# Modulated transformer block with windowed and context attention, pooling, squared-ReLU MLP

A Trainium2 kernel in Tile, and a series of changes to it. Each change is traced through the code, then its result is given.

The kernel splits most fp32 matmul operands into a high F32R part and a low remainder, and forms products on PE from these parts into PSUM. Attention runs over 16 blocks and 4 key groups: queries and keys are transposed on PE, logits go to a three-bank tile `ps_s`, and softmax runs on DVE, ACT and GpSimd with the negated row maximum as bias. The MLP uses seven block products per pair in `ORDER`, writes its hidden planes to `hs_scr`, and then combines seven more products per output block. Tiles come from tagged pools with a fixed number of slots, and a slot is handed on when every access of its former tile is done. Semaphores follow from these accesses, and the PE order is the code order inside the manual schedules.

## The inputs

The reference program's inputs, by name, type and shape:

~~~text
x: float32 [1, 2048, 1024]
c: float32 [1, 1024]
ctx: float32 [1, 256, 1024]
c_ctx: float32 [1024]
w_ada: float32 [1, 1024, 6144]
b_ada: float32 [1, 6144]
w_in: float32 [1, 1024, 4096]
w_attn_branch: float32 [1, 1024, 1024]
w_pool: float32 [1, 4, 128, 256]
pool_scale: float32 [1, 1024]
attn_sink: float32 [1, 16]
w_out: float32 [1, 1024, 1024]
ln1_g: float32 [1, 1024]
ln1_b: float32 [1, 1024]
w_mlp_in: float32 [1, 1024, 4096]
w_mlp_out: float32 [1, 4096, 1024]
ln2_g: float32 [1, 1024]
ln2_b: float32 [1, 1024]
~~~

## The kernel

This version passes the check below. Parts that the changes do not touch are left out, as marked.

~~~python
import math
from contextlib import ExitStack
import numpy as np
import concourse.bass as bass
import concourse.tile as tile
from concourse import mybir
from concourse._compat import with_exitstack
F32 = mybir.dt.float32
F32R = mybir.dt.float32r
AF = mybir.ActivationFunctionType
ALU = mybir.AluOpType
PSUM = bass.MemoryType.PSUM
P = 128
D = 1024
T = 2048
KT = D // P
NB = T // P
CTX = 256
HD = 64
NG = 4
QG = 4
DFF = 4096
CH = 1024
UW = CH + 8
PW = CH + 16
ALPHA = 2.0 ** 0.25
EPS = 1e-6
NEG = -1e30
EXP_LN = "natural_log_exp_and_others"
# ... lines 30 to 34 left out
):
# ... lines 36 to 45 left out
    def sbuf(name, side="left"):
        return tc.tile_pool(name=name, bufs=1, side=side, reuse_waits="tile")
    def split(hi, lo, src, lo_eng=None, hi_eng=None):
        if hi_eng is None:
            act.copy(hi, src)
        else:
            hi_eng.tensor_copy(hi, src)
        (lo_eng or dve).tensor_tensor(lo, src, hi.bitcast(F32), ALU.subtract)
    def mm3(ps, stat, mov, first, last):
        (sh, sl), (mh, ml) = stat, mov
        pe.matmul(ps, sh, mh, start=first, stop=False)
        pe.matmul(ps, sh, ml, start=False, stop=False)
        pe.matmul(ps, sl, mh, start=False, stop=last)
    const = ctx.enter_context(sbuf("const"))
    ident = const.tile([P, P], F32, name="ident")
    mod = const.tile([P, 48, 2], F32, name="mod")
    badat = const.tile([P, 48], F32, name="badat")
    pscale = const.tile([P, KT], F32, name="pscale")
    invt = const.tile([P, 4, 16], F32, name="invt")
    eps = const.tile([P, 1], F32, name="eps")
    dve.memset(eps, EPS)
    cs = const.tile([P, KT, 2], F32, name="cs")
    act.preload_act_table_set(EXP_LN)
    def ln_stats(small, src, tag, st=None):
        if st is not None:
            return ln_root(small, st, tag)
        st = small.tile([P, 2, 6], F32, name="st", tag=f"st{tag}", bufs=3)
        for i in range(2):
            dve.bn_stats(st[:, i, :], src[:, i * 512:(i + 1) * 512])
        return ln_root(small, st, tag)
    def ln_root(small, st, tag):
        mv = small.tile([P, 8], F32, name="mv", tag=f"mv{tag}", bufs=4)
        dve.bn_aggr(mv[:, 0:2], st)
        act.activation(mv[:, 2:3], mv[:, 1:2], AF.Ln, bias=eps)
        act.activation(mv[:, 3:4], mv[:, 2:3], AF.Exp, scale=-0.5)
        dve.tensor_scalar(mv[:, 4:5], mv[:, 1:2], EPS, None, ALU.add)
        dve.scalar_tensor_tensor(mv[:, 5:6], mv[:, 3:4], mv[:, 3:4], mv[:, 4:5], op0=ALU.mult, op1=ALU.mult)
        dve.tensor_scalar(mv[:, 6:7], mv[:, 5:6], -0.5, 1.5, ALU.mult, ALU.add)
        dve.tensor_tensor(mv[:, 7:8], mv[:, 3:4], mv[:, 6:7], ALU.mult)
        return mv[:, 0:1], mv[:, 7:8]
    p1 = ExitStack()
    big = p1.enter_context(sbuf("p1big"))
    psb = p1.enter_context(tc.tile_pool(name="psb", bufs=1, space=PSUM, reuse_waits="tile"))
# ... lines 89 to 92 left out
    RA = (rp, "a", 8)
    def raw_tile(shape):
        return rp.tile(shape, F32, name="raw", tag="raw", bufs=2)
    def slot(where, i, shape, dt, name):
        pl, tag, n = where
        return pl.tile(shape, dt, name=name, tag=f"{tag}{i}", bufs=n)
    def ps512(name, tag="misc", bufs=1):
        return psb.tile([P, 512], F32, name=name, tag=tag, bufs=bufs)
    wk = [(rp.tile([P, 4, 512], F32R, name="wkh", tag="raw", bufs=2), wkp.tile([P, 4, 512], F32R, name=f"wkl{h}"))
          for h in range(2)]
    krh = big.tile([P, NG, 6 * P], F32R, name="krh")
    krl = big.tile([P, NG, 6 * P], F32R, name="krl")
    vring = big.tile([P, 4, NG, 2, HD], F32R, name="vring")
    kch = big.tile([P, NG, CTX], F32R, name="kch")
    kcl = big.tile([P, NG, CTX], F32R, name="kcl")
    vctx = big.tile([P, 2, NG, 2, HD], F32R, name="vctx")
    mask = big.tile([P, 1408], F32, name="mask")
    sinkt = big.tile([P, 16], F32, name="sinkt")
    nsink = big.tile([P, 16], F32, name="nsink")
    start = ExitStack()
    spw = start.enter_context(sbuf("start"))
    pst = start.enter_context(tc.tile_pool(name="pst", bufs=1, space=PSUM, reuse_waits="tile"))
    w_ada_r = w_ada.rearrange("(k p) n -> p k n", p=P)
    w_in_r = w_in.rearrange("(k p) n -> p k n", p=P)
    def load_x(src, r0, pl=None):
        t = (pl or big).tile([P, D], F32, name="xt", tag="x", bufs=3 if pl else 1)
        sp.dma_start(t, src[r0:r0 + P, :])
        return t
    def ada_load(c):
        ws = []
        for h in range(4):
            w = slot(RA, h % 2 if c < 3 else 1, [P, 2, 512], F32, "adaw")
            sp.dma_start(w, w_ada_r[:, 2 * h:2 * h + 2, c * 512:(c + 1) * 512])
            ws.append(w)
        return ws
    def ada_use(c, ws):
# ... lines 129 to 131 left out
        row = big.tile([P, 512], F32, name="row", tag="q", bufs=4)
# ... lines 133 to 140 left out
    def wk_load(d0, h):
        w = spw.tile([P, 4, 256], F32, name="wraw", tag="wraw", bufs=2)
        sp.dma_start(w, w_in_r[:, 4 * h:4 * h + 4, 1024 + d0:1280 + d0])
        split(*(t[:, :, d0:d0 + 256] for t in wk[h]), w)
    def wq_load(k):
        w = spw.tile([P, 1024], F32, name="wraw", tag="wraw", bufs=2)
        sp.dma_start(w, w_in_r[:, k, 0:1024])
        hl = [slot(RA, i, [P, 1024], F32R, f"wq{i}") for i in range(2)]
        split(*hl, w, pool if k < 6 else None)
        wq.append(hl)
    ct = big.tile([P, KT, 2], F32, name="ct", tag="q", bufs=4)
# ... lines 152 to 168 left out
    sg = big.tile([P, KT, 2], F32, name="sg", tag="q", bufs=4)
# ... lines 170 to 176 left out
    def normalise(xt):
        mu, rs = ln_stats(big, xt, "x")
        dve.tensor_scalar(xt, xt, mu, rs, ALU.subtract, ALU.mult)
    class MakeU:
        def __init__(self, xt, col, spill, pl=None, lo_eng=pool, ps=("misc", 1), act_h=()):
            self.xt, self.col, self.spill, self.pl, self.lo_eng, self.ps, self.act_h = xt, col, spill, pl, lo_eng, ps, act_h
            self.parts, self.u = [], []
        def turn(self, h):
            uh = (self.pl or big).tile([P, 4, P], F32R, name="uh", tag="uh", bufs=5 if self.pl else 3)
            ul = (self.pl or big).tile([P, 4, P], F32R, name="ul", tag="ul", bufs=5 if self.pl else 3)
            u = big.tile([P, 4, P], F32, name="u", tag="u", bufs=2)
# ... lines 188 to 203 left out
        def part(self, h):
            (uh, ul), u = self.parts[h], self.u[h]
            for k in range(0, 4, 2):
                self.lo_eng.tensor_tensor(ul[:, k:k + 2], u[:, k:k + 2], uh[:, k:k + 2].bitcast(F32), ALU.subtract)
    def proj_step(ps, u, k, c0):
        uh, ul = (t[:, k % 4, :] for t in u[k // 4])
        wh, wl = (t[:, c0:c0 + 512] for t in wq[k]) if c0 < 1024 else (t[:, k % 4, :] for t in wk[k // 4])
        pe.matmul(ps, uh, wh, start=k == 0, stop=False)
        pe.matmul(ps, uh, wl, start=False, stop=False)
        pe.matmul(ps, ul, wh, start=False, stop=k == KT - 1)
    def proj_units(name, u, c0, finish, alloc=None):
        box = []
        def step(k):
            if k == 0:
                box.append(alloc() if alloc else ps512(name, "proj"))
            proj_step(box[0], u(), k, c0)
            if k == KT - 1:
                finish(box[0])
        return [lambda k=k: step(k) for k in range(KT)]
    def rope(src, rt, dup=None):
        n = src.shape[1] // HD
        t1 = big.tile([P, 256], F32, name="t1", tag="rt1", bufs=1)
        t2 = big.tile([P, 256], F32, name="t2", tag="rt2", bufs=1)
# ... lines 227 to 240 left out
    def put_kt(dst, kd):
        pt = ps512("ps_kt")
        for g in range(NG):
            pe.transpose(pt[:, g * P:(g + 1) * P], kd[:, g].rearrange("p a d -> p (a d)"), ident)
        v = pt.rearrange("p (g t) -> p g t", g=NG)
        for h, l in dst:
            split(h, l, v)
    def put_v(dst, ps):
        v = ps[:, 256:512].rearrange("p (g d) -> p g d", g=NG)
        split(dst[:, :, 0, :], dst[:, :, 1, :], v)
    def kdup():
        return big.tile([P, NG, 2, HD], F32, name="kd", tag="kd", bufs=1)
    rts, kds = {}, {}
    def kv_units(b, alloc=None):
        def finish(ps):
            ks = big.tile([P, 256], F32, name="ks", tag="ks", bufs=1)
            act.copy(ks, ps[:, 0:256])
            put_v(vring[:, b % 4], ps)
            rt = big.tile([P, P], F32, name="rt", tag="rt", bufs=2)
            sp.dma_start(rt, rope_in[b])
            rts[b] = rt
            kds[b] = kdup()
            rope(ks, rt, kds[b])
        return proj_units("ps_kv", lambda: us[b], 1024, finish, alloc)
    def k_store(b):
        pos = [b % 4 + 4, b % 4] if (b >= 4 and b % 4 < 2) else [b % 4]
        put_kt([(krh[:, :, q * P:(q + 1) * P], krl[:, :, q * P:(q + 1) * P]) for q in pos], kds.pop(b))
    qs = {}
    def q_units(b, h):
        def finish(ps):
            q = big.tile([P, 512], F32, name="qsb", tag="q", bufs=4)
            qs[b, h] = q
            act.copy(q, ps)
            for i in range(2):
                rope(q[:, i * 256:(i + 1) * 256], rts[b])
        return proj_units("ps_q", lambda: us[b], h * 512, finish)
    def run(units):
        for f in units:
            f()
    def load_block(b):
        if b < NB:
            xtiles[b] = load_x(x, b * P)
    mks = {}
    def u_begin(b):
        if b < NB:
            normalise(xtiles[b])
            mks[b] = MakeU(xtiles.pop(b), 0, b)
            us[b] = mks[b].parts
    def u_turn(b, h):
        if b < NB:
            mks[b].turn(h)
    def u_part(b, h):
        if b < NB:
            mks[b].part(h)
    xtiles = {}
    def ctx_units(i, m, alloc):
        def finish(ps):
            kd = kdup()
            act.copy(kd, ps[:, 0:256].rearrange("p (g d) -> p g d", g=NG).unsqueeze(2).broadcast_to([P, NG, 2, HD]))
            put_v(vctx[:, i], ps)
            put_kt([(kch[:, :, i * P:(i + 1) * P], kcl[:, :, i * P:(i + 1) * P])], kd)
        return proj_units("ps_ckv", lambda: m.parts, 1024, finish, alloc)
    def first(name, i):
        return lambda: pst.tile([P, 512], F32, name=name, tag=f"e{i}", bufs=1)
# ... lines 305 to 307 left out
    m4 = [MakeU(xc[0], 1, None, spw, dve, pt2), MakeU(xc[1], 1, None, spw, dve, pt2, (0, 1)),
          MakeU(x01[0], 0, 0, spw, dve, pt2), MakeU(x01[1], 0, 1, None, dve, pt2, (0, 1))]
    us = {0: m4[2].parts, 1: m4[3].parts}
    units = [ctx_units(0, m4[0], lambda: ps512("ps_ckv", "po")), ctx_units(1, m4[1], first("ps_ckv", 0)),
             kv_units(0, first("ps_kv", 1)), kv_units(1, first("ps_kv", 2))]
    for c in (0, 2):
# ... lines 314 to 319 left out
    for f in units:
        run(f[:4])
    for m, f in zip(m4, units):
        m.turn(1)
        m.part(1)
        run(f[4:])
    load_block(2)
    wq = []
    for k in range(KT):
        wq_load(k)
    k_store(0)
    run(q_units(0, 0))
    k_store(1)
    run(q_units(0, 1))
    start.close()
    at = ExitStack()
    ap_ = at.enter_context(sbuf("attn"))
    pss = at.enter_context(tc.tile_pool(name="pss", bufs=1, space=PSUM, reuse_waits="tile"))
    def keys(b):
        l = [] if b == 0 else [("r", b - 1)]
        r = [] if b == NB - 1 else [("r", b + 1)]
        return l + [("r", b)] + r + [("c", 0), ("c", 1)]
    def q_part(b, g):
        pq = ps512("ps_qt")[0:HD]
        for j in range(QG):
            c = (g % 2) * 256 + j * HD
            pe.transpose(pq[:, j * P:(j + 1) * P], qs[b, g // 2][:, c:c + HD], ident)
        qt = ap_.tile([P, 512], F32R, name="qt", tag="qt", bufs=2)
        split(qt[0:HD], qt[HD:P], pq)
        return qt
    class Soft:
        def __init__(self, b, g, qt):
            self.b, self.g, self.qt = b, g, qt
            self.kk = keys(b)
            self.n = len(self.kk) * P
            self.sm = ap_.tile([P, 3, QG], F32, name="sm", tag="sm", bufs=3)
            self.probs = []
        def logits(self, j):
            b, g, n, sm = self.b, self.g, self.n, self.sm
            nl = n - CTX
            lo = 512 - nl
            p0 = (max(b - 1, 0) - 4 * max(0, (b - 1) // 4)) * P
            if b == 0:
                mk = mask[:, 640:1152], mask[:, 896:1408]
            elif b == NB - 1:
                mk = mask[:, 0:512], mask[:, 256:768]
            else:
                mk = mask[:, 512:1152], mask[:, 256:896]
            ps = pss.tile([P, 1536], F32, name="ps_s", tag="s", bufs=1)
            pieces = [(ps[:, lo:512], ps[:, 512:768], ps[:, lo:768]),
                      (ps[:, 1024:1024 + nl], ps[:, 768:1024], ps[:, 768:1024 + nl])]
            for z in range(2):
                loc, cx, _ = pieces[z]
                lh = self.qt[:, (j + z) * P:(j + z + 1) * P]
                for i, (kr, kc) in enumerate(((krh, kch), (krl, kcl))):
                    pe.matmul(loc, lh, kr[:, g, p0:p0 + nl], start=i == 0, stop=i == 1)
                    pe.matmul(cx, lh, kc[:, g, :], start=i == 0, stop=i == 1)
            for z in range(2):
                s = ap_.tile([P, 642], F32, name="s", tag="s", bufs=8)
                h = g * QG + j + z
                pool.tensor_copy(s[:, n:n + 1], nsink[:, h:h + 1])
                dve.tensor_tensor_reduce(out=s[:, 0:n], in0=pieces[z][2], in1=mk[z], op0=ALU.add, op1=ALU.min,
                                         scale=-1.0 / math.sqrt(HD), scalar=nsink[:, h:h + 1], accum_out=sm[:, 0, j + z:j + z + 1])
                self.probs.append(s)
        def expo(self, j):
            s, sm, n = self.probs[j], self.sm, self.n
            act.activation(s[:, 0:n + 1], s[:, 0:n + 1], AF.Exp, bias=sm[:, 0, j:j + 1], scale=-1.0,
                           accum_out=sm[:, 1, j:j + 1])
            dve.reciprocal(sm[:, 2, j:j + 1], sm[:, 1, j:j + 1])
            pool.tensor_scalar(s[:, 0:n], s[:, 0:n], sm[:, 2, j:j + 1], 1.0, ALU.mult, ALU.mult)
    class Values:
        def __init__(self, soft):
            self.s = soft
            pairs = [[[(z, i), (z, i + 1)] for i in (0, 2)] for z in range(2)]
            self.units = pairs[0] + ([[(0, 4), (1, 4)]] if len(soft.kk) == 5 else []) + pairs[1]
            self.order = [k for u in self.units for k in u]
            self.p = {}
        def turn(self, u):
# ... lines 398 to 400 left out
            pt = ps512("ps_pt", "pt", 2)
            for x, (z, i) in enumerate(self.units[u]):
                for j in range(2):
                    o = ((i + 2) % n if j else i) * P
                    c = (2 * x + j) * P
                    pe.transpose(pt[:, c:c + P], self.s.probs[2 * z + j][:, o:o + P], ident)
            ph = ap_.tile([P, 512], F32R, name="ph", tag="ph", bufs=3)
            pl = ap_.tile([P, 512], F32R, name="pl", tag="pl", bufs=3)
            split(ph, pl, pt)
            self.p[u] = ph, pl
        def mul(self, u):
# ... lines 412 to 414 left out
            if u == 0:
                self.po = ps512("ps_o", "po")
            for x, (z, i) in enumerate(self.units[u]):
                kind, kb = kk[i]
                v = (vring[:, kb % 4, g] if kind == "r" else vctx[:, kb, g]).rearrange("p a d -> p (a d)")
                mine = [k for k in self.order if k[0] == z]
                for w in range(2):
                    pe.matmul(self.po[:, z * 256:(z + 1) * 256], v, self.p[u][w][:, x * 256:(x + 1) * 256],
                              start=w == 0 and mine[0] == (z, i), stop=w == 1 and mine[-1] == (z, i))
            del self.p[u]
        def store(self):
            b, g = self.s.b, self.s.g
            tmp = ap_.tile([HD, 512], F32, name="otmp", tag="otmp", bufs=1)
            o = ap_.tile([HD, 512], F32, name="o", tag="o", bufs=1)
            act.copy(tmp, self.po[HD:P])
            act.copy(o, self.po[0:HD])
            pool.tensor_tensor(o, o, tmp, ALU.add)
            dst = a_scr[:, 2 * g:2 * g + 2, b * P:(b + 1) * P].rearrange("(e d) c t -> d c e t", e=2)
            ov = o.rearrange("d (c e t) -> d c e t", c=2, e=2)
            for c in range(2):
                sp.dma_start(dst[:, c], ov[:, c])
    order = [(b, g) for b in range(NB) for g in range(NG)]
    def block_units(b):
        units = []
        if b == 0:
            after = {0: [lambda: u_begin(2)], 2: [lambda: u_turn(2, 0)], 4: [lambda: u_part(2, 0)],
                     12: [lambda: u_turn(2, 1)], 14: [lambda: u_part(2, 1), lambda: load_block(3)]}
            units += [[f] + after.get(i, []) for i, f in enumerate(q_units(1, 0) + q_units(1, 1))]
        if b + 2 < NB:
            after = {2: [lambda: u_begin(b + 3)], 7: [lambda: u_turn(b + 3, 0)], 9: [lambda: u_part(b + 3, 0)],
                     13: [lambda: k_store(b + 2)], 19: [lambda: u_turn(b + 3, 1)], 20: [lambda: load_block(b + 4)],
                     21: [lambda: u_part(b + 3, 1)]}
            units += [[f] + after.get(i, []) for i, f in enumerate(kv_units(b + 2) + q_units(b + 2, 0) + q_units(b + 2, 1))]
        return units
    pending = []
    def fill(n):
        for _ in range(n):
            if pending:
                run(pending.pop(0))
    pending += block_units(0)
    with tc.manual_schedule(engines={mybir.EngineType.PE}):
# ... lines 456 to 469 left out
    UP = (0, 344, 688)
    def load_u(xs, u0, uu, pieces=1):
        def step(kk):
            raw = raw_tile([P, 2, UW])
            sp.dma_start(raw, u_scr[:, 2 * kk:2 * kk + 2, u0:u0 + UW])
            for k in range(2):
                uh = slot(xs, 0, [P, UW], F32R, "uh2")
                ul = slot(xs, 1, [P, UW], F32R, "ul2")
                for z in [slice(i, i + UW // pieces) for i in range(0, UW, UW // pieces)]:
                    split(uh[:, z], ul[:, z], raw[:, k, z])
                uu.append((uh, ul))
        return [lambda kk=kk: step(kk) for kk in range(4)]
    uu0 = []
    early = []
    def early_pool(g):
        def begin():
            raw = big.tile([P, KT, P], F32, name="w1", tag="x", bufs=1)
            sp.dma_start(raw, w_in_r[:, :, 1536 + g * P:1536 + (g + 1) * P])
            both = twp.tile([P, 2, KT, P], F32R, name="w1s", tag="w1s", bufs=1)
            w.extend((both[:, 0], both[:, 1]))
            split(*w, raw)
            pt = ptp.tile([P, PW], F32, name="pt1", tag="pt1", bufs=2)
            pool.memset(pt[:, 0:8], 0.0)
            early.append(pt)
        def step(i, k):
            if k == 0:
                box[i] = ps512("ps_p", "proj")[:, 0:344]
            wh, wl = w
            uh, ul = (t[:, UP[i]:UP[i] + 344] for t in uu0[k])
            pe.matmul(box[i], wh[:, k, :], uh, start=k == 0, stop=False)
            pe.matmul(box[i], wh[:, k, :], ul, start=False, stop=False)
            pe.matmul(box[i], wl[:, k, :], uh, start=False, stop=k == KT - 1)
            if k == KT - 1:
                act.copy(early[g][:, 8 + UP[i]:8 + UP[i] + 344], box[i])
        box, w = {}, []
        return [[begin]] + [u for i in range(3) for u in [[lambda i=i, k=k: step(i, k)] for k in range(KT)] + [[]]]
    PLAN = ("A0 f f T2 M0 E0 E1 f T3 M1 A2 T4 M2 E2 E3 Q f N0 M3 f f N1 M4 S",
# ... lines 507 to 509 left out
    TPLAN = "A0 f f T2 M0 E0 E1 f T3 M1 A2 f T4 M2 E2 E3 Q f N0 M3 f f f N1 M4 S"
# ... lines 511 to 555 left out
    pp = ctx.enter_context(tc.tile_pool(name="ps2", bufs=1, space=PSUM, reuse_waits="tile"))
    HALF = ((0, 512), (512, 512))
    def ps2(name, tag="b", bufs=6):
        return pp.tile([P, 512], F32, name=name, tag=tag, bufs=bufs)
    def wtile(src, shape, scale=None, pieces=1, lo=None):
# ... lines 561 to 564 left out
        wh = lp.tile(shape, F32R, name="wh", tag="wh", bufs=2)
        wl = lp.tile(shape, F32R, name="wl", tag="wl", bufs=2)
# ... lines 567 to 569 left out
        return wh, wl
    def wcols(src, c0, scale=None, pieces=1, lo=None):
        return wtile(src.rearrange("(k p) n -> p k n", p=P)[:, :, c0:c0 + 256], [P, KT, 256], scale, pieces, lo)
    def chan_mm(pss_, w, c, movs):
        wh, wl = w
        for k in range(KT):
            for ps, (mh, ml) in zip(pss_, movs[k]):
                pe.matmul(ps, wh[:, k, c:c + P], mh, start=k == 0, stop=False)
                pe.matmul(ps, wh[:, k, c:c + P], ml, start=False, stop=False)
            for ps, (mh, ml) in zip(pss_, movs[k]):
                pe.matmul(ps, wl[:, k, c:c + P], mh, start=False, stop=k == KT - 1)
    w_first = wcols(w_in, 1792, pieces=4)
    ones = lp.tile([P, P], F32, name="ones")
    dve.memset(ones, 1.0)
    gb = [lp.tile([P, D], F32, name=f"gb{i}") for i in range(2)]
    for i, c0 in enumerate((2 * D, 5 * D)):
        sp.dma_start(gb[i], b_row[c0:c0 + D].partition_broadcast(P))
    def ada_load(i):
        part, n = i // 4, i % 4
        c0 = (2, 4, 3, 5)[part] * D + n * 256
        raw = raw_tile([P, KT, 256])
        sp.dma_start(raw, w_ada_r[:, :, c0:c0 + 256])
        acc = lp.tile([P, 256], F32, name="adacc", tag="adacc", bufs=2)
        dve.tensor_scalar(acc, raw[:, 0, :], cs[:, 0, 0:1], None, ALU.mult)
        for k in range(1, KT):
            dve.scalar_tensor_tensor(acc, raw[:, k, :], cs[:, k, 0:1], acc, op0=ALU.mult, op1=ALU.add)
        return part, n, c0, acc
# ... lines 597 to 610 left out
    for c in range(2):
# ... lines 612 to 617 left out
        def ada_next(n=1):
            while ada_open:
                ada_sum(*ada_open.pop(0))
            for _ in range(n):
                if ada_todo:
                    ada_open.append(ada_load(ada_todo.pop(0)))
# ... lines 624 to 630 left out
        def p_group(w, g):
            pss_ = [ps2("ps_p")[:, 0:344] for _ in range(3)]
            chan_mm(pss_, w, (g % 2) * P, up)
            pt = ptp.tile([P, PW], F32, name="pt1", tag="pt1", bufs=2)
            o = 8 if c == 0 else 0
            z = 0 if c == 0 else UW
            pool.memset(pt[:, z:z + 8], 0.0)
            for i in range(3):
                act.copy(pt[:, o + i * 344:o + (i + 1) * 344], pss_[i])
            return pt
        def p_finish(pt, g):
# ... lines 642 to 660 left out
            wr = lp.tile([P, 256], F32, name="wpr", tag="t512", bufs=3)
            sp.dma_start(wr, w_pool[g])
            wh = lp.tile([P, 256], F32R, name="wph", tag="wph", bufs=1)
            wl = lp.tile([P, 256], F32R, name="wpl", tag="wpl", bufs=1)
# ... lines 665 to 699 left out
        for n in range(4):
            w = wcols(w_in, 2048 + n * 256)
            for jj in range(2):
                ps = [ps2("ps_ga") for _ in HALF]
                chan_mm(ps, w, jj * P, um)
                s = slot(ys, 0, [P, CH], F32, "sa")
                for i, (a, m) in enumerate(HALF):
                    act.activation(s[:, a:a + m], ps[i], AF.Sigmoid)
                sa.append(s)
                ada_next(n < 3)
        w_first = wcols(w_ab, 0)
        av = []
        for kk in range(4):
            raw = raw_tile([P, 2, CH])
            sp.dma_start(raw, a_scr[:, 2 * kk:2 * kk + 2, t0:t0 + CH])
            for k in range(2):
                hv = []
                for h in range(2):
                    t = slot(xs, h, [P, 2, 512], F32R, "av")
                    split(t[:, 0, :], t[:, 1, :], raw[:, k, h * 512:(h + 1) * 512])
                    hv.append((t[:, 0, :], t[:, 1, :]))
                av.append(hv)
        mg = []
        for n in range(4):
            w = wcols(w_ab, n * 256) if n else w_first
            for jj in range(2):
                j = 2 * n + jj
                ps = [ps2("ps_ab") for _ in HALF]
                chan_mm(ps, w, jj * P, av)
                hv = []
                for h, (a, m) in enumerate(HALF):
                    s = sa[j][:, a:a + m]
                    dve.tensor_tensor(s, ps[h], s, ALU.mult)
                    pool.tensor_tensor(s, s, m0[j][:, a:a + m], ALU.add)
                    t = slot(xs if c == 1 and j == 0 else ys, h, [P, 2, 512], F32R, "mg")
                    split(t[:, 0, :], t[:, 1, :], s)
                    hv.append(t)
                mg.append(hv)
        ada_next(0)
        tc.keep_in_program_order(act.preload_act_table_set(EXP_LN))
        accs = []
        for b in range(8):
            acc = slot(xs, 0, [P, D], F32, "acc")
            sp.dma_start(acc, x[t0 + b * P:t0 + (b + 1) * P, :])
            accs.append(acc)
        def ln_params(g, b):
            pr = lp.tile([P, 2, D], F32, name="lnp", tag="lnp", bufs=1)
            sp.dma_start(pr[:, 0, :], g.partition_broadcast(P))
            sp.dma_start(pr[:, 1, :], b.partition_broadcast(P))
            return pr
        def out_mm(w, n, b):
            ps = ps2("ps_out")[:, 0:256]
            wh, wl = w
            bs = slice((b % 4) * P, (b % 4 + 1) * P)
            for k in range(KT):
                t = mg[k][b // 4]
                mm3(ps, (t[:, 0, bs], t[:, 1, bs]), (wh[:, k, :], wl[:, k, :]), k == 0, k == KT - 1)
            a = accs[b][:, n * 256:(n + 1) * 256]
            dve.scalar_tensor_tensor(a, a, ALPHA, ps, op0=ALU.mult, op1=ALU.add)
            dve.bn_stats(st1[:, b, n, :], a)
        st1 = lp.tile([P, 8, 4, 6], F32, name="st1", tag="adacc", bufs=2)
        def normal(dst, src):
            mu, rs = ln_stats(lp, src, "z")
            nm = lp.tile([P, 1], F32, name="nm", tag="nm", bufs=2)
            dve.scalar_tensor_tensor(nm, mu, -1.0, rs, op0=ALU.mult, op1=ALU.mult)
            act.activation(dst, src, AF.Identity, scale=rs, bias=nm)
        def ln_affine(t, pr, st=None):
            mu, rs = ln_stats(lp, t, "z", st)
            nm = lp.tile([P, 1], F32, name="nm", tag="nm", bufs=2)
            dve.scalar_tensor_tensor(nm, mu, -1.0, rs, op0=ALU.mult, op1=ALU.mult)
            h = D // 2
            act.activation(t[:, 0:h], t[:, 0:h], AF.Identity, scale=rs, bias=nm)
            dve.scalar_tensor_tensor(t[:, h:D], t[:, h:D], mu, pr[:, 0, h:D], op0=ALU.subtract, op1=ALU.mult)
            pool.tensor_tensor(t[:, 0:h], t[:, 0:h], pr[:, 0, 0:h], ALU.mult)
            dve.scalar_tensor_tensor(t[:, h:D], t[:, h:D], rs, pr[:, 1, h:D], op0=ALU.mult, op1=ALU.add)
            pool.tensor_tensor(t[:, 0:h], t[:, 0:h], pr[:, 1, 0:h], ALU.add)
        ln1p = ln_params(ln1_g, ln1_b)
        xn = []
        def ln1_u(b):
            n = slot(xs, 1, [P, D], F32, "xn")
            normal(n, accs[b])
            xn.append(n)
        def u2_half(h, c=c, t0=t0, xn=xn, ys=ys):
            for kp in range(4):
                f = slot(ys, 0, [P, 2, 512], F32, "u2f")
                for kk in range(2):
                    k = 2 * kp + kk
                    ps = ps2("ps_u2", "u", 2)
                    for i in range(4):
                        pe.transpose(ps[:, i * P:(i + 1) * P], xn[4 * h + i][:, k * P:(k + 1) * P], ident)
                    act.activation(f[:, kk], ps, AF.Identity, scale=mod[:, 32 + k, 0:1], bias=mod[:, 24 + k, 0:1])
                v = f.rearrange("p k (b r t) -> p k b r t", r=2, t=P)
                a11, a12, a21, a22 = v[:, 0, :, 0], v[:, 1, :, 0], v[:, 0, :, 1], v[:, 1, :, 1]
                s = slot(ys, 1, [P, 4, 256], F32, "u2s")
                sv = [s[:, i].rearrange("p (b t) -> p b t", t=P) for i in range(4)]
                pool.tensor_tensor(sv[0], a21, a22, ALU.add)
                pool.tensor_tensor(sv[1], sv[0], a11, ALU.subtract)
                pool.tensor_tensor(sv[2], a11, a21, ALU.subtract)
                pool.tensor_tensor(sv[3], a12, sv[1], ALU.subtract)
                dst = us_scr[c][:, :, kp, h * 256:(h + 1) * 256]
                for pl, t in enumerate((a11, a12, a22)):
                    sp.dma_start(dst[:, pl].rearrange("p (b t) -> p b t", t=P), t)
                sp.dma_start(dst[:, 3:7], s)
# ... lines 803 to 809 left out
        for b in range(8):
# ... lines 811 to 813 left out
            ln_affine(accs[b], ln1p, st1[:, b])
            sp.dma_start(x1_scr[t0 + b * P:t0 + (b + 1) * P, :], accs[b])
            if b:
                ln1_u(b - 1)
            if b == 5:
                u2_half(0)
        ln1_u(7)
        late = [lambda f=u2_half: f(1)]
    sp.dma_start(g2_scr, gb[1][0:1, :].rearrange("a d -> (a d)"))
    run(late)
    lpx.close()
    ptx.close()
    rpx.close()
    ORDER = (1, 6, 2, 7, 5, 4, 3)
    PLANE = {1: 0, 2: 1, 4: 2, 5: 3, 6: 4, 7: 5, 3: 6}
    mp = ctx.enter_context(sbuf("mlp"))
    m1 = ExitStack()
    m1p = m1.enter_context(sbuf("mlp1"))
    ms3 = ExitStack()
    ms3.enter_context(tc.manual_schedule(engines={mybir.EngineType.PE}))
    def rtile():
        return mp.tile([P, 2, 4, P], F32R, name="R", tag="R", bufs=8)
    def sttile(name):
        return m1p.tile([P, 512], F32, name=name, tag="st", bufs=14)
    w1v = w_mlp_in.rearrange("(k two p) n -> p two k n", two=2, p=P)
    class Pair:
        def __init__(self, c, n):
            self.c, self.n, self.R = c, n, {}
        def load(self):
            self.raw = m1p.tile([P, 2, 4, 256], F32, name="sraw", tag="sraw", bufs=3)
            for k in range(2):
                sp.dma_start(self.raw[:, k], w1v[:, k, :, self.n * 256:(self.n + 1) * 256])
            b11, b12, b21, b22 = self.b = [self.raw[:, k, :, h * P:(h + 1) * P] for k in range(2) for h in range(2)]
            self.op = {1: b11, 2: b21, 3: b22, 4: b11, 7: b12}
        def add(self):
            b11, b12, b21, b22 = self.b
            for p in (5, 6):
                self.op[p] = m1p.tile([P, 4, P], F32, name="ext", tag="ext", bufs=4)
            pool.tensor_tensor(self.op[5], b12, b11, ALU.subtract)
            pool.tensor_tensor(self.op[6], b22, self.op[5], ALU.subtract)
            pool.tensor_tensor(b12, b22, b12, ALU.subtract)
        def step(self, p):
            if p == 1:
                self.add()
            t = rtile()
            split(t[:, 0], t[:, 1], self.op[p])
            self.R[p] = t
            if p == 1:
                pool.tensor_tensor(self.b[0], self.b[2], self.op[6], ALU.subtract)
        def square(self, t, src):
            act.activation(t, src, AF.Relu)
            act.activation(t, t, AF.Square)
        def put(self, p, t):
            sp.dma_start(hs_scr[self.c][PLANE[p]][:, :, self.n, :], t.rearrange("p (b t) -> p b t", t=P))
        def prod(self, p, L):
            if p in (1, 6, 5):
# ... lines 870 to 873 left out
            for k in range(4):
                m = L[k // 2]
                mm = ((r[:, 0, k], m[:, 0, k % 2]), (r[:, 0, k], m[:, 1, k % 2]), (r[:, 1, k], m[:, 0, k % 2]))
                for i, (a, b) in enumerate(mm):
                    pe.matmul(ps, a, b, start=p in (1, 6, 5) and k == 0 and i == 0, stop=k == 3 and i == 2,
                              skip_group_check=p not in (1, 6, 5))
            add, sub = ALU.add, ALU.subtract
            if p == 1:
                self.x = sttile("cx")
                act.copy(self.x, ps)
            elif p == 6:
                self.u2 = sttile("cu")
                dve.tensor_tensor(self.u2, ps, self.x, add)
            elif p == 2:
                self.h11 = sttile("c11")
                self.square(self.h11, ps)
                self.put(1, self.h11)
            elif p == 7:
                self.u3 = sttile("cv")
                dve.tensor_tensor(self.u3, ps, self.x, add)
            elif p == 5:
                h22 = self.u3
                dve.tensor_tensor(h22, ps, self.u3, add)
                self.square(h22, h22)
                self.put(4, h22)
            elif p == 4:
                h21, h22 = self.x, self.u3
                dve.tensor_tensor(h21, ps, self.x, add)
# ... lines 902 to 911 left out
                dve.tensor_tensor(h12, ps, self.u2, add)
                self.square(h12, h12)
                self.put(2, h12)
                s4 = sttile("s4")
                pool.tensor_tensor(s4, h12, self.s[1], sub)
                self.put(3, s4)
    Lc = [{}, {}]
    def l_fill(c, p):
        raw = m1p.tile([P, 4, 512], F32, name="rw", tag="rw", bufs=2)
        sp.dma_start(raw, us_scr[c][:, PLANE[p]])
        Lc[c][p] = []
        for j in range(2):
            if (p, j) in ((1, 0), (1, 1), (6, 0)):
                t = m1p.tile([P, 2, 2, 512], F32R, name="Lb", tag="Lb", bufs=3)
            else:
                t = mp.tile([P, 2, 2, 512], F32R, name="La", tag="La", bufs=11)
            split(t[:, 0], t[:, 1], raw[:, 2 * j:2 * j + 2])
            Lc[c][p].append(t)
    pairs = [Pair(c, n) for c in range(2) for n in range(16)]
    groups = [pairs[0:2]] + [[q] for q in pairs[2:14]] + [pairs[14:16], pairs[16:18]] + [[q] for q in pairs[18:]]
    seq = [(g, p, q) for g in groups for p in ORDER for q in g]
    for q in pairs[0:2]:
        q.load()
    prep = [(p, q) for _, p, q in seq]
    AHEAD = 7
    for i in range(AHEAD):
        if i % 2 == 0:
            l_fill(0, ORDER[i // 2])
        prep[i][1].step(prep[i][0])
    for p in ORDER[4:]:
        l_fill(0, p)
    for i, (g, p, q) in enumerate(seq):
        n = q.c * 16 + q.n
        if p == 1 and n + 2 < len(pairs):
            pairs[n + 2].load()
        q.prod(p, Lc[q.c][p])
        if q is pairs[15]:
            l_fill(1, p)
        if i + AHEAD < len(prep):
            prep[i + AHEAD][1].step(prep[i + AHEAD][0])
    m1.close()
    m2p = ctx.enter_context(sbuf("mlp2"))
    w2v = w_mlp_out.rearrange("(n two p) d -> p two n d", two=2, p=P)
    NI = 8
    def w2_tile(src):
        t = m2p.tile([P, 2, 512], F32, name="w2", tag="w2", bufs=4)
        sp.dma_start(t, src)
        return t
    def w2_fill(p, j):
        jj = slice(2 * j, 2 * j + 2)
        b = lambda k, n: w2_tile(w2v[:, k, jj, n * 512:(n + 1) * 512])
        if p == 1:
            t = b(0, 0)
        elif p == 6:
            b12, t, b11 = b(0, 1), b(1, 1), b(0, 0)
            pool.tensor_tensor(t, t, b12, ALU.subtract)
            sp.dma_start(t3_scr[:, jj], t)
            pool.tensor_tensor(b11, t, b11, ALU.add)
            t = b11
            sp.dma_start(t2_scr[:, jj], t)
        elif p == 2:
            t = b(1, 0)
        elif p == 7:
            t = w2_tile(t3_scr[:, jj])
        elif p == 5:
            t, b11 = b(0, 1), b(0, 0)
            pool.tensor_tensor(t, t, b11, ALU.subtract)
        elif p == 4:
            t, t2 = b(1, 0), w2_tile(t2_scr[:, jj])
            pool.tensor_tensor(t, t, t2, ALU.subtract)
        else:
            t = b(1, 1)
        l = mp.tile([P, 2, 2, 512], F32R, name="La", tag="La", bufs=11)
        split(l[:, 0], l[:, 1], t)
        L2[p].append(l)
    L2 = {p: [] for p in ORDER}
    R2 = {}
    def h_fill(p, i):
        R2[p, i] = []
        for z in range(2):
            raw = m2p.tile([P, 8, P], F32, name="hraw", tag="hraw", bufs=3)
            sp.dma_start(raw, hs_scr[i // 4][PLANE[p]][:, i % 4, 8 * z:8 * z + 8, :])
            for k in (0, 4):
                t = rtile()
                split(t[:, 0], t[:, 1], raw[:, k:k + 4])
                R2[p, i].append(t)
    w2_fill(1, 0)
    h_fill(1, 0)
    for j in range(1, 8):
        w2_fill(1, j)
        if j == 4:
            h_fill(1, 1)
    rows = []
    for name, v in (("g2", g2_scr), ("ln2g", ln2_g), ("ln2b", ln2_b)):
        r = m2p.tile([P, D], F32, name=name)
        sp.dma_start(r, v.partition_broadcast(P))
        rows.append(r)
    g2r, ln2gr, ln2br = rows
    st2 = m2p.tile([P, NB, 2, 6], F32, name="st2")
    def ctile(name):
        return m2p.tile([P, 512], F32, name=name, tag="C", bufs=24)
    def resid(t, b, n):
        cc = slice(n * 512, (n + 1) * 512)
        xt = m2p.tile([P, 512], F32, name="x1", tag="x1", bufs=3)
        sp.dma_start(xt, x1_scr[b * P:(b + 1) * P, cc])
        pool.tensor_tensor(t, t, g2r[:, cc], ALU.mult)
        dve.scalar_tensor_tensor(t, xt, ALPHA, t, op0=ALU.mult, op1=ALU.add)
        dve.bn_stats(st2[:, b, n, :], t)
    def ln2(halves, b, last):
        mu, rs = ln_root(m2p, st2[:, b], "z")
        nm = m2p.tile([P, 1], F32, name="nm", tag="nm", bufs=2)
        dve.scalar_tensor_tensor(nm, mu, -1.0, rs, op0=ALU.mult, op1=ALU.mult)
        for n, t in enumerate(halves):
            cc = slice(n * 512, (n + 1) * 512)
            if n == 0:
                act.activation(t, t, AF.Identity, scale=rs, bias=nm)
# ... lines 1028 to 1032 left out
            sp.dma_start(out[b * P:(b + 1) * P, cc], t)
    cx, cu, cv, c22 = {}, {}, {}, {}
    def prod2(p, i):
        ps = ps2("ps_y")
        for n in range(16):
            r, m = R2[p, i][n // 4], L2[p][n // 2]
            mm = ((r[:, 0, n % 4], m[:, 0, n % 2]), (r[:, 0, n % 4], m[:, 1, n % 2]), (r[:, 1, n % 4], m[:, 0, n % 2]))
            for z, (a, b) in enumerate(mm):
                pe.matmul(ps, a, b, start=n == 0 and z == 0, stop=n == 15 and z == 2)
        del R2[p, i]
        add = ALU.add
        if p == 1:
            cx[i] = ctile("cx")
            act.copy(cx[i], ps)
        elif p == 6:
            cu[i] = ctile("cu")
            dve.tensor_tensor(cu[i], ps, cx[i], add)
        elif p == 2:
            t = cx.pop(i)
            dve.tensor_tensor(t, ps, t, add)
            resid(t, 2 * i, 0)
            sp.dma_start(x1_scr[2 * i * P:(2 * i + 1) * P, 0:512], t)
        elif p == 7:
            cv[i] = ctile("cv")
            dve.tensor_tensor(cv[i], ps, cu[i], add)
        elif p == 5:
            c22[i] = ctile("c22")
            dve.tensor_tensor(c22[i], ps, cv[i], add)
            dve.tensor_tensor(cu[i], ps, cu[i], add)
            resid(c22[i], 2 * i + 1, 1)
        elif p == 4:
            t = cv.pop(i)
            dve.tensor_tensor(t, ps, t, add)
            resid(t, 2 * i + 1, 0)
            ln2((t, c22.pop(i)), 2 * i + 1, False)
        else:
            c11 = ctile("c11")
# ... lines 1070 to 1073 left out
            ln2((c11, t), 2 * i, i == NI - 1)
    todo = [(p, i) for p in ORDER for i in range(NI)]
    for n, (p, i) in enumerate(todo):
        prod2(p, i)
        if p != 3:
            w2_fill(ORDER[ORDER.index(p) + 1], i)
        if n + 2 < len(todo):
            h_fill(*todo[n + 2])
    ms3.close()
_INS = ["x", "cvec", "ctxt", "w_ada", "b_ada", "b_row", "w_in", "w_ab", "w_pool", "pool_scale", "sink", "w_out",
# ... lines 1084 to 1118 left out
def kernel(**inputs):
    import concourse.bacc as bacc
    from concourse.bass_utils import run_bass_kernel_spmd
    nc = bacc.Bacc("TRN2", target_bir_lowering=False, num_devices=1, dynamic_dma_scratch_size=1024)
    arrays = _arrays(inputs)
    aps = {k: nc.dram_tensor(k, v.shape, mybir.dt.from_np(v.dtype), kind="ExternalInput").ap() for k, v in arrays.items()}
    aps["out"] = nc.dram_tensor("out", (T, D), F32, kind="ExternalOutput").ap()
    with tile.TileContext(nc, schedule_with_timeline_sim=True) as tc:
        block_kernel(tc, **aps)
    r = run_bass_kernel_spmd(nc, [arrays], core_ids=[0])
    return r.results[0]["out"][None]
~~~

## The check

Each version is built for the chip and then run in the instruction-level simulator with its race detector on. The run must end, and the outputs must be finite and agree with the reference within bounds. A version can fail by a data race (a PSUM bank conflict among them), a semaphore race, a deadlock, NaN or inf, wrong values, a read of memory that it has not written, or a refusal by the build. The simulator fills memory that was never written with NaN and refuses most reads of bytes that still belong to an earlier tile. Tile gives a tile its slot at its first write; tiles of one tag take their slots in the order in which the code first writes them, while other ready work may be reordered; a deadlock over slots is found when the kernel is built.

## Change 1, to the kernel above

This one passes the check and is taken as given; a later change starts from it.

~~~diff
--- before.py
+++ after.py
@@ -927,6 +927,27 @@
                 t = mp.tile([P, 2, 2, 512], F32R, name="La", tag="La", bufs=11)
             split(t[:, 0], t[:, 1], raw[:, 2 * j:2 * j + 2])
             Lc[c][p].append(t)
+    w2v = w_mlp_out.rearrange("(n two p) d -> p two n d", two=2, p=P)
+    L2 = {p: [] for p in ORDER}
+    R2 = {}
+    def latile():
+        return mp.tile([P, 2, 2, 512], F32R, name="La", tag="La", bufs=11)
+    def w2_first(j):
+        raw = m1p.tile([P, 4, 512], F32, name="rw", tag="rw", bufs=2)
+        sp.dma_start(raw, w2v[:, 0, 4 * j:4 * j + 4, 0:512])
+        return [lambda z=z: w2_split(raw[:, 2 * z:2 * z + 2]) for z in range(2)]
+    def w2_split(raw):
+        l = latile()
+        split(l[:, 0], l[:, 1], raw)
+        L2[1].append(l)
+    def h_first(i):
+        raw = m1p.tile([P, 16, P], F32, name="hr", tag="sraw", bufs=3)
+        sp.dma_start(raw, hs_scr[0][PLANE[1]][:, i])
+        R2[1, i] = []
+        for k in range(0, 16, 4):
+            t = rtile()
+            split(t[:, 0], t[:, 1], raw[:, k:k + 4])
+            R2[1, i].append(t)
     pairs = [Pair(c, n) for c in range(2) for n in range(16)]
     groups = [pairs[0:2]] + [[q] for q in pairs[2:14]] + [pairs[14:16], pairs[16:18]] + [[q] for q in pairs[18:]]
     seq = [(g, p, q) for g in groups for p in ORDER for q in g]
~~~

## Change 2, on top of change 1

~~~diff
--- before.py
+++ after.py
@@ -921,7 +921,7 @@
         sp.dma_start(raw, us_scr[c][:, PLANE[p]])
         Lc[c][p] = []
         for j in range(2):
-            if (p, j) in ((1, 0), (1, 1), (6, 0)):
+            if (p, j) in ((4, 1), (3, 0), (3, 1)):
                 t = m1p.tile([P, 2, 2, 512], F32R, name="Lb", tag="Lb", bufs=3)
             else:
                 t = mp.tile([P, 2, 2, 512], F32R, name="La", tag="La", bufs=11)
@@ -970,9 +970,23 @@
             l_fill(1, p)
         if i + AHEAD < len(prep):
             prep[i + AHEAD][1].step(prep[i + AHEAD][0])
+        if q is pairs[31]:
+            if p == 1:
+                parts = w2_first(0) + w2_first(1)
+            elif p == 6:
+                run(parts[:2])
+                parts = parts[2:] + w2_first(2)
+            elif p == 2:
+                run(parts[:2])
+                parts = parts[2:] + w2_first(3)
+            elif p == 7:
+                h_first(0)
+                run(parts[:2])
+            elif p == 5:
+                run(parts[2:])
+    h_first(1)
     m1.close()
     m2p = ctx.enter_context(sbuf("mlp2"))
-    w2v = w_mlp_out.rearrange("(n two p) d -> p two n d", two=2, p=P)
     NI = 8
     def w2_tile(src):
         t = m2p.tile([P, 2, 512], F32, name="w2", tag="w2", bufs=4)
@@ -1002,11 +1016,9 @@
             pool.tensor_tensor(t, t, t2, ALU.subtract)
         else:
             t = b(1, 1)
-        l = mp.tile([P, 2, 2, 512], F32R, name="La", tag="La", bufs=11)
+        l = latile()
         split(l[:, 0], l[:, 1], t)
         L2[p].append(l)
-    L2 = {p: [] for p in ORDER}
-    R2 = {}
     def h_fill(p, i):
         R2[p, i] = []
         for z in range(2):
@@ -1016,12 +1028,6 @@
                 t = rtile()
                 split(t[:, 0], t[:, 1], raw[:, k:k + 4])
                 R2[p, i].append(t)
-    w2_fill(1, 0)
-    h_fill(1, 0)
-    for j in range(1, 8):
-        w2_fill(1, j)
-        if j == 4:
-            h_fill(1, 1)
     rows = []
     for name, v in (("g2", g2_scr), ("ln2g", ln2_g), ("ln2b", ln2_b)):
         r = m2p.tile([P, D], F32, name=name)
~~~

The change moves the Lb tiles to the last three l_fill pieces and fills L2[1], R2[1, 0] and R2[1, 1] around pairs[31] instead of after m1.close(). Two things are to be checked: whether each La and R tile taken there gets a slot whose earlier readers precede its own in PE order, and whether L2[1] receives its eight tiles in the order prod2 indexes them.

When `pairs[31]` begins, the eleven `La` slots hold the second half's pieces (1, 0) to (4, 0), and `Lb` holds (4, 1), (3, 0) and (3, 1). Each new branch stands after `q.prod(p, Lc[q.c][p])`. After products 6, 2, 7 and 5 there are 4, 6, 8 and 10 `La` slots with all reads issued, against 2, 4, 6 and 8 tiles taken. For `R`, `AHEAD = 7` means that no `step` is left at `pairs[31]`. At `h_first(0)` only products 5, 4 and 3 still hold tiles, and 3 + 4 = 7 of 8 slots. `h_first(1)` follows the loop and takes the other four. Every earlier reader therefore precedes in PE order.

`w2_first(j)` loads rows 4j to 4j + 3, and its part z is entry 2j + z. The runs append 0, 1 at product 6, then 2, 3 at 2, then 4, 5 at 7, then 6, 7 at 5. `prod2` indexes `L2[p][n // 2]`, which is this order. The third and fourth `rw` loads follow the splits of the first and second, so two buffers suffice.

Verdict: it passes the check.

Result: the version passed the check.

## Change 3, to the kernel above

~~~diff
--- before.py
+++ after.py
@@ -345,7 +345,9 @@
             c = (g % 2) * 256 + j * HD
             pe.transpose(pq[:, j * P:(j + 1) * P], qs[b, g // 2][:, c:c + HD], ident)
         qt = ap_.tile([P, 512], F32R, name="qt", tag="qt", bufs=2)
-        split(qt[0:HD], qt[HD:P], pq)
+        v, hv, lv = (t.rearrange("d (a z t) -> d z a t", z=2, t=P) for t in (pq, qt[0:HD], qt[HD:P]))
+        split(hv[:, 0], lv[:, 0], v[:, 0])
+        split(lv[:, 1], hv[:, 1], v[:, 1])
         return qt
     class Soft:
         def __init__(self, b, g, qt):
@@ -368,12 +370,14 @@
             ps = pss.tile([P, 1536], F32, name="ps_s", tag="s", bufs=1)
             pieces = [(ps[:, lo:512], ps[:, 512:768], ps[:, lo:768]),
                       (ps[:, 1024:1024 + nl], ps[:, 768:1024], ps[:, 768:1024 + nl])]
+            lh = [self.qt[:, (j + z) * P:(j + z + 1) * P] for z in range(2)]
             for z in range(2):
-                loc, cx, _ = pieces[z]
-                lh = self.qt[:, (j + z) * P:(j + z + 1) * P]
-                for i, (kr, kc) in enumerate(((krh, kch), (krl, kcl))):
-                    pe.matmul(loc, lh, kr[:, g, p0:p0 + nl], start=i == 0, stop=i == 1)
-                    pe.matmul(cx, lh, kc[:, g, :], start=i == 0, stop=i == 1)
+                pe.matmul(pieces[z][0], lh[z], krh[:, g, p0:p0 + nl], start=True, stop=False)
+                pe.matmul(pieces[z][1], lh[z], kch[:, g, :], start=z == 0, stop=False, skip_group_check=z == 1)
+            for z, i in ((0, 0), (1, 1), (1, 0), (0, 1)):
+                hs = slice(z * HD, (z + 1) * HD)
+                k = (krl[hs, g, p0:p0 + nl], kcl[hs, g, :])[i]
+                pe.matmul(pieces[z][i], lh[z][hs], k, start=False, stop=True, skip_group_check=(z, i) == (1, 1))
             for z in range(2):
                 s = ap_.tile([P, 642], F32, name="s", tag="s", bufs=8)
                 h = g * QG + j + z
~~~

The change swaps the high and low halves of qt for odd heads and limits the krl and kcl matmuls to 64 rows chosen by z. Two things are to be checked: whether rows hs of lh[z] hold the high part of the query for both z, and whether the has_written bits make each first matmul into ps overwrite and each later one add.

`q_part` views `pq` as `d (a z t) -> d z a t`, so z is the head's parity. The first `split` puts even heads' high part in rows 0 to 63, and `split(lv[:, 1], hv[:, 1], v[:, 1])` puts odd heads' in rows 64 to 127. For even `j`, `hs` selects the high part for both z.

`ps` spans three banks of 512 columns. Both context pieces lie in the middle bank, at 512 to 767 and 768 to 1023. `start=z == 0` clears its bits once, the z == 1 matmul finds clear bits and overwrites, and later ones add.

In `for z, i in ((0, 0), (1, 1), (1, 0), (0, 1)):` the pair (1, 1) has its stationary operand in rows 64 to 127 and (0, 1) in rows 0 to 63. Both write the middle bank on all 128 partitions. Between them stands only (1, 0), into the third bank, and no wait. The PSUM page of the Trainium skill states that different row tiles cannot access one bank at the same time and that software must synchronise them. Program order does not end (1, 1) before (0, 1) starts, so the two writes race.

Verdict: it fails with a data race.

Result: the version failed with a data race.

~~~text
PsumBankConflict: PSUM bank conflict (core 0): PE WRITE(ps_s_806) and the earlier PE WRITE(ps_s_806) both use PSUM bank 6, partitions 0-31, and nothing orders them: the earlier instruction is PE instruction #272 and engine PE is only synchronized with PE instructions through #257. PSUM collision: two Tensor Engine matmuls from different row tiles (stationary operands at SBUF partitions 64 and 0, tiling mode 64x128) write the same PSUM bank quadrant (partitions 0-127 and 0-127) without ordering. The PE array runs different row tiles of one tiling mode concurrently; on trn2 this is NRT error 1004 (PSUM_COLLISION) at 4 or more fp32 columns per matmul and silently wrong sums at 1-2 columns. Order the two with a semaphore wait, or put them on different banks. (neuron-cc's scheduler fences such pairs, in a pass concourse does not run; Tile serializes the accesses to each PSUM bank.)
[cut]
~~~

## Change 4, to the kernel above

~~~diff
--- before.py
+++ after.py
@@ -345,7 +345,9 @@
             c = (g % 2) * 256 + j * HD
             pe.transpose(pq[:, j * P:(j + 1) * P], qs[b, g // 2][:, c:c + HD], ident)
         qt = ap_.tile([P, 512], F32R, name="qt", tag="qt", bufs=2)
-        split(qt[0:HD], qt[HD:P], pq)
+        v, hv, lv = (t.rearrange("d (a z t) -> d z a t", z=2, t=P) for t in (pq, qt[0:HD], qt[HD:P]))
+        split(hv[:, 0], lv[:, 0], v[:, 0])
+        split(lv[:, 1], hv[:, 1], v[:, 1])
         return qt
     class Soft:
         def __init__(self, b, g, qt):
~~~

The change splits pq in two calls, placing the high part of odd heads in qt[HD:P] and their low part in qt[0:HD]. Two things are to be checked: whether rows 0 to 63 and 64 to 127 of krh, krl, kch and kcl hold equal values in every column logits reads, and whether both split calls accept operands starting at different partitions.

`put_kt` transposes `kd[:, g].rearrange("p a d -> p (a d)")`, so rows 0 to 63 come from a = 0 and rows 64 to 127 from a = 1. For the context, `act.copy` broadcasts `ps[:, 0:256]` over that axis. For the ring, `rope` receives the tile of `kdup()` as `dup`. The kernel before the change multiplies rows 0 to 63 by a query's high part and rows 64 to 127 by its low part, which gives q·k only when both halves hold k. `logits` contracts all 128 rows, so for odd heads the two terms of one sum change places.

The second call copies PSUM rows 0 to 63 to SBUF rows 64 to 127; ACT already shifts partitions in `act.copy(tmp, self.po[HD:P])`. Its subtraction reads `v[:, 1]` in PSUM from row 0 and `lv[:, 1]` in SBUF from row 64. The VectorE page of the Trainium skill limits the start quadrants of two SBUF inputs, and here there is one. The two calls together write all 512 columns of both halves.

Verdict: it passes the check.

Result: the version passed the check.

## Change 5, on top of change 2

~~~diff
--- before.py
+++ after.py
@@ -1028,6 +1028,12 @@
                 t = rtile()
                 split(t[:, 0], t[:, 1], raw[:, k:k + 4])
                 R2[p, i].append(t)
+    w2_fill(1, 0)
+    h_fill(1, 0)
+    for j in range(1, 8):
+        w2_fill(1, j)
+        if j == 4:
+            h_fill(1, 1)
     rows = []
     for name, v in (("g2", g2_scr), ("ln2g", ln2_g), ("ln2b", ln2_b)):
         r = m2p.tile([P, D], F32, name=name)
~~~

The change restores, after h_fill, the calls that fill L2[1] through w2_fill and R2[1, 0] and R2[1, 1] through h_fill, beside the fills made around pairs[31]. Two things are to be checked: whether the further La and R tiles can all obtain slots before prod2 runs, and whether the entries prod2 reads from L2[1] and R2 are the matching blocks of w2v and hs_scr.

After the loop, eight of the eleven `La` slots hold `L2[1]` entries 0 to 7, which `prod2` will read. The other three held pieces of the second half, whose products on `pairs[31]` are issued. The restored `w2_fill(1, j)` calls append entries 8 to 15. Only their own `split` touches these tiles, so each is released after it, and eight tiles pass through three slots without waiting for `prod2`. For `R`, `h_first` fills eight tiles in the 8 slots. `R2[p, i] = []` drops them, no matmul names them, and each is released after its `split`, so the eight tiles of `h_fill` follow into those slots.

`prod2` takes `L2[p][n // 2]` for n from 0 to 15, which reaches entries 0 to 7 only. Those hold rows 2j and 2j + 1 of `w2v[:, 0, :, 0:512]`. `R2[1, i]` now holds four tiles from `hs_scr[0][PLANE[1]]` at block i, for n 0 to 3, 4 to 7, 8 to 11 and 12 to 15, which is what `R2[p, i][n // 4]` expects. No operand of a product changes in value.

Verdict: it passes the check.

Result: the version passed the check.

## Change 6, to the kernel above

~~~diff
--- before.py
+++ after.py
@@ -368,12 +368,14 @@
             ps = pss.tile([P, 1536], F32, name="ps_s", tag="s", bufs=1)
             pieces = [(ps[:, lo:512], ps[:, 512:768], ps[:, lo:768]),
                       (ps[:, 1024:1024 + nl], ps[:, 768:1024], ps[:, 768:1024 + nl])]
+            lh = [self.qt[:, (j + z) * P:(j + z + 1) * P] for z in range(2)]
             for z in range(2):
-                loc, cx, _ = pieces[z]
-                lh = self.qt[:, (j + z) * P:(j + z + 1) * P]
-                for i, (kr, kc) in enumerate(((krh, kch), (krl, kcl))):
-                    pe.matmul(loc, lh, kr[:, g, p0:p0 + nl], start=i == 0, stop=i == 1)
-                    pe.matmul(cx, lh, kc[:, g, :], start=i == 0, stop=i == 1)
+                pe.matmul(pieces[z][0], lh[z], krh[:, g, p0:p0 + nl], start=True, stop=False)
+                pe.matmul(pieces[z][1], lh[z], kch[:, g, :], start=z == 0, stop=False, skip_group_check=z == 1)
+            for z, i in ((0, 0), (1, 1), (1, 0), (0, 1)):
+                hs = slice(z * HD, (z + 1) * HD)
+                k = (krl[hs, g, p0:p0 + nl], kcl[hs, g, :])[i]
+                pe.matmul(pieces[z][i], lh[z][hs], k, start=False, stop=True, skip_group_check=(z, i) == (1, 1))
             for z in range(2):
                 s = ap_.tile([P, 642], F32, name="s", tag="s", bufs=8)
                 h = g * QG + j + z
~~~

The change issues the krh and kch matmuls first, then multiplies krl and kcl by only the 64 rows of lh[z] that hs selects. Two things are to be checked: whether cleared has_written bits let the z == 1 context matmul overwrite its columns without start, and whether the rows of qt in hs hold the high part of the query for both z.

`ps` spans three banks of 512 columns, and the middle one holds both context pieces, 512 to 767 and 768 to 1023. The z == 0 context matmul starts and clears that bank's bits. The z == 1 matmul finds its own columns clear, overwrites, and the later ones add.

`split(qt[0:HD], qt[HD:P], pq)` puts the high part in rows 0 to 63 for every head. For z == 1, `hs` is rows 64 to 127, so `lh[z][hs]` is the low part and high(q)·low(k) is missing for odd heads. That is a fault in the values, which are compared only after the run has ended.

The run does not get that far. In the second loop (1, 1) reads its stationary operand from rows 64 to 127 and (0, 1) from rows 0 to 63, and both write the middle bank on all 128 partitions. Only (1, 0), into the third bank, stands between them, and nothing waits. The Trainium skill's PSUM page leaves it to software to keep different row tiles off one bank at the same time. PE may have both in flight, so the writes collide.

Verdict: it fails with a data race.

Result: the version failed with a data race.

~~~text
PsumBankConflict: PSUM bank conflict (core 0): PE WRITE(ps_s_804) and the earlier PE WRITE(ps_s_804) both use PSUM bank 6, partitions 0-31, and nothing orders them: the earlier instruction is PE instruction #272 and engine PE is only synchronized with PE instructions through #257. PSUM collision: two Tensor Engine matmuls from different row tiles (stationary operands at SBUF partitions 64 and 0, tiling mode 64x128) write the same PSUM bank quadrant (partitions 0-127 and 0-127) without ordering. The PE array runs different row tiles of one tiling mode concurrently; on trn2 this is NRT error 1004 (PSUM_COLLISION) at 4 or more fp32 columns per matmul and silently wrong sums at 1-2 columns. Order the two with a semaphore wait, or put them on different banks. (neuron-cc's scheduler fences such pairs, in a pass concourse does not run; Tile serializes the accesses to each PSUM bank.)
[cut]
~~~
